# A change to a kernel

A Trainium2 kernel in Tile. Each change is traced through the code before it is run; then its result is given, and at the end why.

## The inputs

From the reference program:

~~~python
D_MODEL = 1024
BATCH = 1
SEQ = 1024
DEPTH = 1
HEAD_DIM = 64
RWKV_HEADS = 16
RWKV_DIM = RWKV_HEADS * HEAD_DIM
DECAY_LORA = 64
AAA_LORA = 64
GATE_LORA = 160
GN_EPS = HEAD_DIM * 1e-5
RWKV_IN = 3 * RWKV_DIM + DECAY_LORA + AAA_LORA + GATE_LORA
DIL_GROUPS = ((128, 1), (512, 4), (2048, 16))
HEADS_PER_GROUP = 4
ATTN_HEADS = 3 * HEADS_PER_GROUP
ATTN_DIM = ATTN_HEADS * HEAD_DIM
ATTN_OUT_DIM = HEADS_PER_GROUP * HEAD_DIM
IN_SPLITS = (RWKV_DIM, RWKV_DIM, RWKV_DIM, DECAY_LORA, AAA_LORA, GATE_LORA,
             ATTN_DIM, ATTN_DIM, ATTN_DIM, D_MODEL, D_MODEL)
N_IN = RWKV_IN + 3 * ATTN_DIM + 2 * D_MODEL
MEM_LEN = 256
XATTN_HEADS = 4
XATTN_HEAD_DIM = D_MODEL // XATTN_HEADS
FFN_DIM = 4 * D_MODEL
NORM_EPS = 1e-6
kernel_name = 'hybrid_rwkv7_dilated_alibi_gated'
_drawn_inputs = setup_inputs
def setup_inputs(seed: int = 0) -> dict:
    key = jax.random.key(seed)
    ks = jax.random.split(key, 32)
    f32 = jnp.float32
    nrm = lambda k, shape, scale: jax.random.normal(k, shape, f32) * scale
    L = DEPTH
    return {
        'x': jax.random.normal(ks[0], (BATCH, SEQ, D_MODEL), f32),
        'mem': jax.random.normal(ks[1], (BATCH, MEM_LEN, D_MODEL), f32),
        'norm_mix_g': 1.0 + nrm(ks[2], (L, D_MODEL), 0.02),
        'w_in': nrm(ks[3], (L, D_MODEL, N_IN), D_MODEL ** -0.5),
        'shift_mu': jax.random.uniform(ks[4], (L, RWKV_IN), f32),
        'w0': jax.random.uniform(ks[5], (L, RWKV_DIM), f32, -5.0, 1.0),
        'w2': nrm(ks[6], (L, DECAY_LORA, RWKV_DIM), 0.1),
        'a0': nrm(ks[7], (L, RWKV_DIM), 0.1),
        'a2': nrm(ks[8], (L, AAA_LORA, RWKV_DIM), 0.1),
        'g2': nrm(ks[9], (L, GATE_LORA, RWKV_DIM), GATE_LORA ** -0.5),
        'k_k': 0.85 + nrm(ks[10], (L, RWKV_DIM), 0.05),
        'k_a': 1.0 + nrm(ks[11], (L, RWKV_DIM), 0.05),
        'r_k': nrm(ks[12], (L, RWKV_HEADS, HEAD_DIM), 0.1),
        'gn_w': 1.0 + nrm(ks[13], (L, RWKV_DIM), 0.02),
        'gn_b': nrm(ks[14], (L, RWKV_DIM), 0.02),
        'p_rwkv': nrm(ks[15], (L, RWKV_DIM, D_MODEL), RWKV_DIM ** -0.5),
        'p_attn': nrm(ks[16], (L, ATTN_OUT_DIM, D_MODEL), ATTN_OUT_DIM ** -0.5),
        'w_out': nrm(ks[17], (L, D_MODEL, D_MODEL), D_MODEL ** -0.5),
        'norm_x_g': 1.0 + nrm(ks[18], (L, D_MODEL), 0.02),
        'norm_mem_g': 1.0 + nrm(ks[19], (L, D_MODEL), 0.02),
        'xa_wq': nrm(ks[20], (L, D_MODEL, D_MODEL), D_MODEL ** -0.5),
        'xa_wkv': nrm(ks[21], (L, D_MODEL, 2 * D_MODEL), D_MODEL ** -0.5),
        'xa_wo': nrm(ks[22], (L, D_MODEL, D_MODEL), D_MODEL ** -0.5),
        'norm_ffn_g': 1.0 + nrm(ks[23], (L, D_MODEL), 0.02),
        'ffn_w1': nrm(ks[24], (L, D_MODEL, FFN_DIM), D_MODEL ** -0.5),
        'ffn_w2': nrm(ks[25], (L, FFN_DIM, D_MODEL), FFN_DIM ** -0.5),
        'norm_final_g': 1.0 + nrm(ks[26], (D_MODEL,), 0.02),
    }
def setup_inputs(seed=0):
    import zlib
    import numpy as np
    out = dict(_drawn_inputs(seed))
    spreads = {}
    factors = {'norm_mix_g': 4.315,
     'w2': 3.72,
     'a0': 4.51,
     'k_k': 28.34,
     'k_a': 3.465,
     'gn_w': 34.568,
     'gn_b': 38.099,
     'norm_x_g': 8.0,
     'norm_mem_g': 8.0,
     'norm_ffn_g': 15.519,
     'norm_final_g': 7.811}
    for name, (base, spread) in spreads.items():
        noise = np.random.default_rng([zlib.crc32(name.encode()), seed]).standard_normal(out[name].shape)
        drawn = base * np.exp(spread * noise) if base else spread * noise
        out[name] = __import__('jax').numpy.asarray(drawn.astype(out[name].dtype))
    for name, factor in factors.items():
        out[name] = (out[name] * factor).astype(out[name].dtype)
    return out
~~~

## The kernel

This version passes the check below. Parts that the changes do not touch are left out, as marked.

~~~python
import math
from contextlib import ExitStack
import concourse.bass as bass
import concourse.tile as tile
from concourse import mybir
from concourse.masks import make_identity
from concourse._compat import with_exitstack
F32 = mybir.dt.float32
F32R = mybir.dt.float32r
AF = mybir.ActivationFunctionType
ALU = mybir.AluOpType
AX = mybir.AxisListType
PSUM = bass.MemoryType.PSUM
DRAM = bass.MemoryType.DRAM
P = 128
D = 1024
S = 1024
H2 = 512
NK = 8
CH = 64
RWKV_IN = 3360
ADIM = 768
# ... lines 23 to 35 left out
def hybrid_layer(ctx, tc, x, mem, norm_mix_g, w_in, shift_mu, w0, w2, a0, a2, g2, k_k, k_a, r_k, gn_w, gn_b,
# ... lines 37 to 42 left out
    def nm(s):
        cnt[0] += 1
        return f"{s}_{cnt[0]}"
    const = ctx.enter_context(tc.tile_pool(name="const", bufs=1, reuse_waits="tile"))
    dram = ctx.enter_context(tc.tile_pool(name="dram", bufs=1, space=DRAM))
    xscr = dram.tile([D, S], F32, name="xscr")
    yscr = dram.tile([D, S], F32, name="yscr")
    gdscr = dram.tile([160, S], F32, name="gdscr")
    yascr = dram.tile([256, S], F32, name="yascr")
    gtscr = dram.tile([2 * D, S], F32, name="gtscr")
    uscr = dram.tile([16 * 7 * P, H2], F32, name="uscr")
    oscr = [[dram.tile([S, 132], F32, name=f"oscr{a}{b}") for b in range(3)] for a in range(2)]
    rings = {}
    mms, wn = [], [0]
    wp = ctx.enter_context(tc.tile_pool(name="wp", bufs=3, reuse_waits="tile"))
    wq, wrp = [], []
    act = ctx.enter_context(tc.tile_pool(name="act", bufs=8, reuse_waits="tile"))
    rings["A"] = rings["B"] = act
# ... lines 61 to 64 left out
    ident = const.tile([P, P], F32, name="ident")
    make_identity(nc, ident)
# ... lines 67 to 81 left out
    def wload(src, nk, m, lo_eng):
        sv = src.rearrange("(k p) c -> p k c", p=P)
        hi, lo = [], []
        for k0 in range(0, nk, 4):
            kn = min(4, nk - k0)
            raw = wrp[-1].tile([P, kn, m], F32, tag="wr", name=nm("wr"))
# ... lines 88 to 90 left out
            h = pool.tile([P, kn, m], F32R, tag="wh", name=nm("wh"))
            nc.scalar.copy(h, raw)
# ... lines 93 to 97 left out
    def mm3(ps, w, acts):
        n = len(acts)
        for k, (h, l, (ah, al)) in enumerate(zip(*w, acts)):
# ... lines 101 to 103 left out
    def mm(ps, lhsT, rhs, start=True, stop=True):
        return nc.tensor.matmul(ps, lhsT, rhs, start=start, stop=stop)
    def split(hi, lo, src, lo_eng=None):
        nc.scalar.copy(hi, src)
# ... lines 108 to 113 left out
    def product(w, acts, evac, m=P, n=H2):
        pa = acc_tile()
        ps = pa[0:m, 0:n]
        for k, (h, l, (ah, al)) in enumerate(zip(*w, acts)):
# ... lines 118 to 124 left out
    def weave(*streams):
        live = [[t0 + (t1 - t0) * 0.5 / n, i, (t1 - t0) / n, g] for i, (g, n, t0, t1) in enumerate(streams)]
# ... lines 127 to 133 left out
    def chain(*gens):
        for g in gens:
            yield from g
    nT = [[act_pair("AB"[h]) for h in range(2)] for k in range(NK)]
    pacc = ctx.enter_context(tc.tile_pool(name="pacc", bufs=2, space=PSUM, reuse_waits="tile"))
# ... lines 139 to 141 left out
        return pacc.tile([P, H2], F32, tag="acc", name=nm("acc"))
    with tc.tile_pool(name="n0", bufs=1, side="right", reuse_waits="tile") as n0, \
            tc.tile_pool(name="n0w", bufs=3, side="right", reuse_waits="tile") as n0w, \
            tc.tile_pool(name="n0r", bufs=2, side="right", reuse_waits="tile") as n0r, \
            tc.tile_pool(name="n0p", bufs=2, space=PSUM, reuse_waits="tile") as n0p:
# ... lines 147 to 153 left out
        for base, src in ((V_GMIX, norm_mix_g[0]), (V_W0, w0[0]), (V_A0, a0[0]), (V_KK, k_k[0]), (V_KA, k_a[0]),
# ... lines 155 to 162 left out
        rsb = n0.tile([P, S], F32, name="rsb")
        def squares(half):
            for j in range(4):
                i = half * 4 + j
                sq = n0w.tile([P, D], F32, tag="sq", name=nm("sq"), bufs=4)
                if j % 2:
                    nc.scalar.activation(sq, xt[i], AF.Square, accum_out=ss[:, i:i + 1])
                else:
                    nc.vector.tensor_tensor_reduce(sq, xt[i], xt[i], scale=1.0, scalar=0.0, op0=ALU.mult, op1=ALU.add,
                                                   accum_out=ss[:, i:i + 1])
        def spread(half):
# ... lines 174 to 176 left out
            for j in range(4):
                i = half * 4 + j
                rb = n0w.tile([P, P], F32, tag="rb", name=nm("rb"), bufs=4)
                nc.vector.tensor_copy(rb, ss[:, i:i + 1].broadcast_to([P, P]))
                mm(pr[:, j * P:(j + 1) * P], rb, ident)
            nc.vector.tensor_copy(rsb[:, half * H2:(half + 1) * H2], pr)
        def tiles(half):
            for d in range(NK):
                pt = n0p.tile([P, H2], F32, tag="t", name=nm("pt"), bufs=4)
                for j in range(4):
                    nc.tensor.transpose(pt[:, j * P:(j + 1) * P], xt[half * 4 + j][:, d * P:(d + 1) * P], ident)
                xs = n0w.tile([P, H2], F32, tag="xs", name=nm("xs"))
                nc.scalar.copy(xs, pt)
                nc.sync.dma_start(xscr[d * P:(d + 1) * P, half * H2:(half + 1) * H2], xs)
                tm = n0w.tile([P, H2], F32, tag="tm", name=nm("tm"))
                nc.vector.scalar_tensor_tensor(tm, pt, vec[:, V_GMIX + d:V_GMIX + d + 1],
                                               rsb[:, half * H2:(half + 1) * H2], op0=ALU.mult, op1=ALU.mult)
                (nc.vector.tensor_copy if d % 2 else nc.scalar.copy)(nT[d][half][0], tm)
# ... lines 195 to 199 left out
        nc.tensor.transpose(pv[:, 0:V_N], vr[0:V_N, :], ident[0:V_N, 0:V_N])
# ... lines 201 to 206 left out
        nc.vector.tensor_scalar(omm, vec[:, 0:26], -1.0, 1.0, op0=ALU.mult, op1=ALU.add)
        nc.vector.tensor_scalar(mul2[:, 1:2], mul2[:, 0:1], -1.0, 1.0, op0=ALU.mult, op1=ALU.add)
        nc.vector.tensor_scalar_mul(vx[:, 0:16], vec[:, V_W0:V_W0 + 16], 0.5)
        nc.vector.tensor_scalar_mul(hka, vec[:, V_KA:V_KA + 8], 0.5)
        nc.vector.tensor_scalar(omhka, vec[:, V_KA:V_KA + 8], -0.5, 1.0, op0=ALU.mult, op1=ALU.add)
# ... lines 212 to 214 left out
    rA = rctx.enter_context(tc.tile_pool(name="rA", bufs=2, side="right", reuse_waits="tile"))
    def att_evac(unit, buf, j, half, ps):
# ... lines 217 to 225 left out
        (nc.vector.tensor_copy if j == 1 else nc.scalar.copy)(o, i)
    def att_buf():
        return rA.tile([P, 4, S], F32, tag="A", name=nm("f"))
    UNITS = [(pp, g) for pp in range(2) for g in (1, 2, 0)]
    with tc.tile_pool(name="ra", bufs=1, side="right", reuse_waits="tile") as ra, \
            tc.tile_pool(name="rb", bufs=2, side="right", reuse_waits="tile") as rb, \
            tc.tile_pool(name="rr", bufs=2, side="right", reuse_waits="tile") as rr, \
            tc.tile_pool(name="r3", bufs=3, side="right", reuse_waits="tile") as r3, \
            tc.tile_pool(name="pms", bufs=3, space=PSUM, reuse_waits="tile") as pms, \
            tc.tile_pool(name="psc", bufs=2, space=PSUM, reuse_waits="tile") as psc, \
            tc.tile_pool(name="py", bufs=1, space=PSUM, reuse_waits="tile") as py:
        wrp.append(rr)
        mskA = ra.tile([P, P], mybir.dt.bfloat16, name="mskA")
        nc.gpsimd.memset(mskA, 1.0)
        for b0 in (0, 64):
            nc.gpsimd.affine_select(mskA[b0:b0 + 64, 0:64], mskA[b0:b0 + 64, 0:64], pattern=[[1, 64]],
                                    compare_op=ALU.is_ge, fill=0.0, base=-1, channel_multiplier=-1)
            nc.gpsimd.affine_select(mskA[b0:b0 + 64, 64:128], mskA[b0:b0 + 64, 64:128], pattern=[[1, 64]],
                                    compare_op=ALU.is_ge, fill=0.0, base=0, channel_multiplier=-1)
# ... lines 245 to 250 stand in the diff
            nc.scalar.activation(dst, ps, AF.Identity, scale=om)
            nc.vector.scalar_tensor_tensor(dst[:, 1:H2], ps[:, 0:H2 - 1], mu, dst[:, 1:H2], op0=ALU.mult, op1=ALU.add)
            if half == 0:
                nc.vector.tensor_scalar_mul(carry, ps[:, H2 - 1:H2], mu)
            else:
                nc.vector.tensor_tensor(dst[:, 0:1], dst[:, 0:1], carry, op=ALU.add)
        def c3(ap):
            return ap.rearrange("p (c t) -> p c t", t=CH)
        def vc(o, p):
            return vec[:, o + p:o + p + 1]
        st = {}
# ... lines 262 to 266 left out
        def low_rank(blk):
            c0, m = ((3072, 128), (3200, 128), (3328, 32))[blk]
            carry = rb.tile([P, 1], F32, tag="carry", name=nm("carry"), bufs=4)
            mu, om = (mul2[:, 0:1], mul2[:, 1:2]) if blk == 2 else (vec[:, 24 + blk:25 + blk], omm[:, 24 + blk:25 + blk])
            def evac(half, ps):
                hs = slice(half * H2, (half + 1) * H2)
                gt = r3.tile([P, H2], F32, tag="gt", name=nm("gt"), bufs=GTB)
                if blk == 2:
                    t = r3.tile([P, H2], F32, tag="sl", name=nm("sl"), bufs=1)
                    nc.scalar.copy(t[0:m, :], ps[m:2 * m, :])
# ... lines 277 to 279 left out
                if blk == 0:
                    nc.scalar.activation(gt[0:64, :], gt[0:64, :], AF.Tanh)
                    nc.scalar.copy(WD[0:64, hs], gt[0:64, :])
                    nc.scalar.copy(AD[64:128, hs], gt[64:128, :])
# ... lines 284 to 287 left out
                else:
                    nc.scalar.activation(gt[0:m, :], gt[0:m, :], AF.Tanh, scale=0.5)
                    nc.gpsimd.tensor_scalar(gt[0:m, :], gt[0:m, :], 0.5, 0.5, op0=ALU.mult, op1=ALU.add)
# ... lines 291 to 294 left out
            elif blk == 1:
                yield from dense(w_in2[:, c0:c0 + m], evac, m)
            else:
                w = []
                for k0 in (0, 4):
                    raw = wrp[-1].tile([P, 4, m], F32, tag="wr", name=nm("wr"))
                    nc.sync.dma_start(raw, w_in2[:, c0:c0 + m].rearrange("(k p) c -> p k c", p=P)[:, k0:k0 + 4, :])
                    h = wp.tile([P, 4, 2 * m], F32R, tag="wh", name=nm("wh"))
                    nc.scalar.copy(h[:, :, 0:m], raw)
# ... lines 304 to 316 left out
        def gate(blk):
            def evac(half, ps):
                gt = r3.tile([P, H2], F32, tag="gt", name=nm("gt"), bufs=GTB)
                nc.scalar.activation(gt, ps, AF.Tanh, scale=0.5)
                nc.gpsimd.tensor_scalar(gt, gt, 0.5, 0.5, op0=ALU.mult, op1=ALU.add)
                nc.sync.dma_start(gtscr[blk * P:(blk + 1) * P, half * H2:(half + 1) * H2], gt)
            yield from dense(w_in2[:, GATE0 + blk * P:GATE0 + (blk + 1) * P], evac)
        def proj(p, cols="rkv"):
            if p not in st:
                st[p] = d = {"rkv": [{}, {}]}
                wa = [(rb if i else wrp[-1]).tile([P, 2, P], dt, tag=("wr", "wa1", "wa2")[i], name=nm("wa"), bufs=1 if i else None)
                      for i, dt in enumerate((F32, F32R, F32R))]
                for j, src in enumerate((w2, a2)):
                    for b0 in (0, 64):
                        nc.sync.dma_start(wa[0][b0:b0 + 64, j, :], src[0, :, p * P:(p + 1) * P])
                nc.scalar.copy(wa[1], wa[0])
                nc.gpsimd.tensor_tensor(wa[2], wa[0], wa[1].bitcast(F32), op=ALU.subtract)
                d["wa"] = wa[1:]
            d = st[p]
            for tg in cols:
                j = "rkv".index(tg)
                carry = rb.tile([P, 1], F32, tag="carry", name=nm("carry"), bufs=4)
                def evac(half, ps):
                    t = rb.tile([P, H2], F32, tag=tg, name=nm(tg), bufs=2)
                    shiftmix(ps, t, half, vec[:, 8 * j + p:8 * j + p + 1], omm[:, 8 * j + p:8 * j + p + 1], carry)
                    d["rkv"][half][tg] = t
                yield from dense(w_in2[:, j * D + p * P:j * D + (p + 1) * P], evac)
        def att_gen(unit, fb):
            fb.append(att_buf())
            buf = fb[0]
            for j in range(3):
                c0 = RWKV_IN + j * ADIM + (unit[1] * 4 + unit[0] * 2) * 64
                yield from dense(w_in2[:, c0:c0 + P], lambda half, ps: att_evac(unit, buf, j, half, ps))
        def block_sum(ps, src):
            hi = r3.tile([P, H2], F32R, tag="sp", name=nm("sp"), bufs=1)
            nc.scalar.copy(hi, src)
            lo = r3.tile([P, H2], F32R, tag="sl", name=nm("sl"), bufs=1)
            nc.vector.tensor_tensor(lo, src, hi.bitcast(F32), op=ALU.subtract)
            mm(ps, bones_r, hi, True, False)
            mm(ps, bones_r, lo, False, True)
        def heads():
            return [slice(64 * h, 64 * h + 64) for h in range(2)]
        def both(fn):
            ps = pms.tile([P, 8, CH], F32, tag="m", name=nm("po"))
            for c in range(8):
                for h, hh in enumerate(heads()):
                    mm(ps[hh, c, :], *fn(c, h, hh))
            return ps
        def prep_a(p, half):
            d = st[p]
            hs = slice(half * H2, (half + 1) * H2)
            r, k, v = [d["rkv"][half].get(x) for x in "rkv"]
            wah, wal = d["wa"]
            d[half] = e = {}
            psw = pms.tile([P, H2], F32, tag="m", name=nm("psw"))
            psa = pms.tile([P, H2], F32, tag="m", name=nm("psa"))
            mm(psw, wah[:, 0, :], WD[:, hs], True, False)
# ... lines 374 to 394 stand in the diff
            yield
            kk = sq
            nc.vector.tensor_scalar_max(kk, pss, 1e-24)
            nc.scalar.activation(kk, kk, AF.Ln, scale=2.0 ** 20)
            nc.scalar.activation(kk, kk, AF.Exp, bias=l2b, scale=-0.5)
            yield
            nc.vector.scalar_tensor_tensor(kk, k, vc(V_KK, p), kk, op0=ALU.mult, op1=ALU.mult)
            nc.vector.scalar_tensor_tensor(sg, ta, 1.0, cs, op0=ALU.add, op1=ALU.mult)
            yield
            nc.gpsimd.tensor_scalar(ta, ta, hka[:, p:p + 1], omhka[:, p:p + 1], op0=ALU.mult, op1=ALU.add)
            nc.vector.tensor_tensor(k, k, ta, op=ALU.mult)
            yield
        def prep_b(p, half):
            d = st[p]
# ... lines 409 to 418 stand in the diff
            yield
            nc.vector.scalar_tensor_tensor(bk[:, :, 0, :], c3(kk), 0.5, c3(sg), op0=ALU.mult, op1=ALU.mult)
            nc.vector.tensor_tensor(bk[:, :, 1, :], c3(k), c3(Gi), op=ALU.mult)
            yield
            nc.vector.tensor_tensor(ar[:, :, 1, :], c3(r), c3(G), op=ALU.mult)
            e["gC"] = gC = rb.tile([P, 8, 1], F32, tag="gC", name=nm("gC"), bufs=4)
            nc.vector.tensor_copy(gC, c3(G)[:, :, CH - 1:CH])
            yield
            if half == 0:
                d["A"] = A = rA.tile([P, 16, 2, P], F32, tag="A", name=nm("A"))
                d["Am"] = A.rearrange("p c h t -> p (c h) t")
            A = d["A"]
            for q in range(2):
                pas = [pms.tile([P, 4, P], F32, tag="m", name=nm("pa")) for _ in range(2)]
                def pa(i, h):
                    return mm(pas[h][:, i, :], bk[64 * h:64 * h + 64, q * 4 + i, :, :],
                              ar[64 * h:64 * h + 64, q * 4 + i, :, :])
                first = pa(0, 1)
                with tc.issue_after(first.ins):
                    pa(0, 0)
                    for i in range(1, 4):
                        for h in range(2):
                            pa(i, h)
                c0 = half * 8 + q * 4
                for h in range(2):
                    nc.vector.tensor_tensor(A[:, c0:c0 + 4, h, :], pas[h],
# ... lines 445 to 451 stand in the diff
            uvp = UV.rearrange("p (q e) f -> p q e f", e=2)
# ... lines 453 to 459 stand in the diff
                    nc.tensor.transpose(pb[:, i, :], bk[:, q * 4 + i, :, :], ident)
                nc.scalar.copy(BK[:, q * 4:q * 4 + 4, :], pb)
                yield
            ps = both(lambda c, h, hh: (d["Am"][64:128, half * 16 + 2 * c + h, 0:64], UV[64:128, c, hh]))
            for hh in heads():
                nc.scalar.copy(UV[0:64, :, hh], ps[hh])
            yield
        def prep_c(p, half):
            d = st[p]
            r, k, v = [d["rkv"][half].get(x) for x in "rkv"]
            nc.vector.scalar_tensor_tensor(r, r, vc(V_RK, p), k, op0=ALU.mult, op1=ALU.mult)
            yield
            psb = pms.tile([P, H2], F32, tag="m", name=nm("psb"))
            block_sum(psb, r)
            yield
            d[half]["bv"] = bv = rb.tile([P, H2], F32, tag="bv", name=nm("bv"), bufs=3)
            nc.vector.tensor_tensor(bv, psb, v, op=ALU.mult)
            nc.gpsimd.tensor_scalar(bv, bv, 1.0, vc(V_GB, p), op0=ALU.mult, op1=ALU.add)
            yield
        def after_scan():
            return tc.issue_after(dve[-1].ins) if dve else ExitStack()
        def solve(p):
            Am = st[p]["Am"]
            L = Am[64:128, :, 0:32]
            tmp = Am[64:128, :, 32:64]
            for b in range(2):
                q0 = 32 * b
                with after_scan():
                    nc.vector.transpose(L[q0:q0 + 32], Am[q0:q0 + 32, :, q0:q0 + 32].rearrange("p m t -> p t m"))
                yield
            for s in range(1, 31):
                n = 31 - s
                tv = tmp[:, 0:n, 0:s]
                with after_scan():
                    nc.vector.tensor_tensor(tv, L[:, s + 1:32, s:s + 1].broadcast_to([64, n, s]),
                                     L[:, s:s + 1, 0:s].broadcast_to([64, n, s]), op=ALU.mult)
                    nc.vector.tensor_tensor(L[:, s + 1:32, 0:s], L[:, s + 1:32, 0:s], tv, op=ALU.add)
                yield
# ... lines 498 to 504 stand in the diff
                q0 = 32 * b
                with after_scan():
                    nc.vector.transpose(Am[q0:q0 + 32, :, q0:q0 + 32].rearrange("p m t -> p t m"), L[q0:q0 + 32])
                yield
            st[p]["XP"] = XP
        def solve_pe(p):
            Am, XP = st[p]["Am"], st[p]["XP"]
            for g in range(2):
                gs = slice(g * 16, g * 16 + 16)
                pp = pms.tile([P, 16, 32], F32, tag="m", name=nm("pp"))
                for e in range(2):
                    with tc.issue_after(mms[-1].ins):
                        for m in range(8 * e, 8 * e + 8):
                            mm(pp[32:64, m, :], Am[0:32, g * 16 + m, 32:64], XP[0:32, g * 16 + m, :])
                    if e:
                        nc.scalar.copy(XP[32:64, gs, :], pp[32:64])
                    yield
            for g in range(2):
                gs = slice(g * 16, g * 16 + 16)
                px = pms.tile([P, 16, 32], F32, tag="m", name=nm("px"))
                for e in range(2):
                    with tc.issue_after(mms[-1].ins):
                        for m in range(8 * e, 8 * e + 8):
                            mm(px[0:32, m, :], XP[32:64, g * 16 + m, :], Am[32:64, g * 16 + m, 32:64])
                    if e:
                        nc.scalar.copy(Am[0:32, gs, 32:64], px[0:32])
                    yield
# ... lines 532 to 543 stand in the diff
            yield
            pu = both(lambda c, h, hh: (Am[0:64, m0 + 2 * c + h, 0:64], UV[0:64, c, hh]))
            for hh in heads():
                nc.scalar.copy(UV[0:64, :, hh], pu[hh])
            yield
            pw = both(lambda c, h, hh: (Am[0:64, m0 + 2 * c + h, 0:64], WT[:, c, hh]))
            Wm = Am[0:64, m0:m0 + 16, 0:64].rearrange("p (c h) t -> p c h t", h=2)
            for h, hh in enumerate(heads()):
# ... lines 552 to 599 stand in the diff
            yield
            nc.vector.scalar_tensor_tensor(y, pm, -1.0 / 64, y, op0=ALU.mult, op1=ALU.add)
            nc.scalar.activation(q, y, AF.Square)
            yield
            pvv = pms.tile([P, H2], F32, tag="m", name=nm("pvv"))
            block_sum(pvv, q)
            yield
            nc.scalar.activation(q, pvv, AF.Ln, bias=eps_g, scale=1.0 / 64)
            nc.scalar.activation(q, q, AF.Exp, scale=-0.5)
            yield
            nc.vector.scalar_tensor_tensor(y, y, vc(V_GW, p), q, op0=ALU.mult, op1=ALU.mult)
# ... lines 611 to 643 stand in the diff
        fbuf = fb[0]
    SLOPES = [2.0 ** (-8.0 * (h + 1) / 12.0) for h in range(12)]
    def hsl(half):
        return slice(half * H2, (half + 1) * H2)
    hp = ctx.enter_context(tc.tile_pool(name="hp", bufs=1, reuse_waits="tile"))
    hT = [[hp.tile([P, H2], F32, name=f"h{d}_{hf}") for hf in range(2)] for d in range(NK)]
    bt = ctx.enter_context(tc.tile_pool(name="bt", bufs=4, reuse_waits="tile"))
    wn[0] = 0
    wrp.append(ctx.enter_context(tc.tile_pool(name="wr", bufs=3, reuse_waits="tile")))
    wq.append(ctx.enter_context(tc.tile_pool(name="wq", bufs=1, reuse_waits="tile")))
    ones = hp.tile([P, P], F32, name="ones")
    nc.gpsimd.memset(ones, 1.0)
    with tc.tile_pool(name="ab", bufs=2, side="right", reuse_waits="tile") as ab, \
            tc.tile_pool(name="yt", bufs=2, side="right", reuse_waits="tile") as ytp, \
            tc.tile_pool(name="aps", bufs=2, space=PSUM, reuse_waits="tile") as aps, \
            tc.tile_pool(name="apt", bufs=2, space=PSUM, reuse_waits="tile") as apt, \
            tc.tile_pool(name="apo", bufs=2, space=PSUM, reuse_waits="tile") as apo:
# ... lines 661 to 666 left out
        def mixture(On, half):
            bs = slice(half * 4, half * 4 + 4)
# ... lines 669 to 677 left out
            for g in range(3):
                nc.vector.tensor_tensor(den[:, g], e[:, g], On[g][:, bs, 130:132], op=ALU.mult)
# ... lines 680 to 682 left out
            for g in range(3):
                nc.vector.tensor_tensor(e[:, g], e[:, g], den[:, 0], op=ALU.mult)
                og = On[g][:, bs, 0:128].rearrange("p b (h d) -> p b h d", h=2)
                nc.vector.tensor_tensor(og, og, e[:, g].unsqueeze(3).broadcast_to([P, 4, 2, 64]), op=ALU.mult)
# ... lines 687 to 689 left out
        def y_attn(O, pp, half):
            pt = apt.tile([P, 4, P], F32, tag="t", name=nm("pty"))
            for q in range(4):
                nc.tensor.transpose(pt[:, q, :], O[:, half * 4 + q, 0:128], ident)
            pt = pt.rearrange("p e t -> p (e t)")
            if pp == 0:
                yc = ab.tile([P, H2], F32, tag="yc", name=nm("yc"), bufs=1)
                nc.scalar.copy(yc, pt)
                nc.sync.dma_start(yascr[0:P, hsl(half)], yc)
            else:
                if half == 0:
                    yb = rA.tile([P, 8, H2], F32R, tag="A", name=nm("yaT"))
# ... lines 702 to 705 left out
        def attend(unit, buf):
# ... lines 707 to 709 left out
            V = buf[:, 3, :].rearrange("p (b f) -> p b f", f=P)
            bias = ab.tile([P, 2, 256], F32, tag="bias", name=nm("bias"), bufs=2)
            for h in range(2):
                nc.gpsimd.tensor_scalar(bias[:, h, :], Tab, -SLOPES[h0 + h] * DILS[g] * 8.0, 0.0,
                                        op0=ALU.mult, op1=ALU.add)
# ... lines 715 to 718 left out
            def turn(q):
                pt = apt.tile([P, 4, P], F32, tag="t", name=nm("ptv"))
                for e in range(4):
                    b = q * 4 + e
                    nc.tensor.transpose(pt[:, e, :], vF[:, b * P:(b + 1) * P], ident)
                nc.scalar.copy(V[:, q * 4:q * 4 + 4, :], pt)
# ... lines 725 to 729 left out
            def scores(b):
                prev = before(b)
                lo = 0 if prev is not None else 128
                sc[b] = sS = ab.tile([P, 2, 256], F32, tag="sS", name=nm("sS"), bufs=2)
                nm2 = ab.tile([P, 2], F32, tag="nm", name=nm("nm"), bufs=4)
                for h in range(2):
                    pS = aps.tile([P, 256], F32, tag="s", name=nm("pS"))
                    hh = slice(64 * h, 64 * h + 64)
                    qb = qF[hh, b * P:(b + 1) * P]
                    if prev == b - 1:
                        mm(pS, qb, kF[hh, prev * P:prev * P + 256])
                    else:
                        if prev is not None:
                            mm(pS[:, 0:128], qb, kF[hh, prev * P:prev * P + P])
                        mm(pS[:, 128:256], qb, kF[hh, b * P:b * P + P])
# ... lines 745 to 751 left out
            def values(b):
                prev, sS = before(b), sc[b]
                kts = (0, 1) if prev is not None else (1,)
                PT = ab.tile([P, 4, P], F32, tag="PT", name=nm("PT"))
                pT = apt.tile([P, 4, P], F32, tag="t", name=nm("pT"))
                for h in range(2):
                    for kt in kts:
                        nc.tensor.transpose(pT[:, h * 2 + kt, :], sS[:, h, kt * P:(kt + 1) * P], ident)
                if prev is not None:
                    (nc.scalar.copy if b % 2 else nc.vector.tensor_copy)(PT, pT)
# ... lines 762 to 765 left out
                for h in range(2):
                    hh = slice(64 * h, 64 * h + 64)
                    for kt in kts:
                        mm(pO[:, hh], PT[:, h * 2 + kt, :], V[:, b if kt else prev, hh], kt == kts[0], kt == 1)
                (nc.vector.tensor_copy if b % 2 else nc.scalar.copy)(Og[:, b, 0:128], pO)
# ... lines 771 to 805 left out
        def y_gate(half, k):
            hs = hsl(half)
            if k == 0:
# ... lines 809 to 814 left out
                for b0 in (0, 32, 64):
                    nc.sync.dma_start(gb[b0:b0 + 32, :], gdscr[128:160, hs])
                nc.scalar.copy(gh[0:96, 1, :], gb[0:96, :])
# ... lines 818 to 820 left out
            kc = slice(k * P, (k + 1) * P)
            gw = [ytp.tile([P, 2, P], dt, tag=f"g2{i}", name=nm("g2")) for i, dt in enumerate((F32, F32R))]
            wl = ytp.tile([P, P], F32R, tag="g2l", name=nm("g2l"))
            nc.sync.dma_start(gw[0][:, 0, :], g2[0, 0:128, kc])
            for b0 in (0, 32, 64):
                nc.sync.dma_start(gw[0][b0:b0 + 32, 1, :], g2[0, 128:160, kc])
            split(gw[1][:, 0, :], wl, gw[0][:, 0, :])
            nc.scalar.copy(gw[1][0:96, 1, :], gw[0][0:96, 1, :])
# ... lines 829 to 834 left out
            mm(pg, gw[1][:, 0, :], gh[:, 0, :], True, False)
            mm(pg, gw[1][:, 0, :], gl, False, False)
            mm(pg, wl, gh[:, 0, :], False, False)
            mm(pg, gw[1][0:96, 1, :], gh[0:96, 1, :], False, True)
            nc.vector.tensor_tensor(yr, pg, yr, op=ALU.mult)
# ... lines 840 to 843 left out
        def rwkv_out(half, d):
            dc = slice(d * P, (d + 1) * P)
            w = wload(p_rwkv[0][:, dc], NK, P, nc.gpsimd)
            gt = bt.tile([P, H2], F32, tag="nt", name=nm("g1"))
            nc.sync.dma_start(gt, gtscr[dc, hsl(half)])
            yield from product(w, yT[half], lambda ps: nc.vector.tensor_tensor(hT[d][half], ps, gt, op=ALU.mult))
        def att_proj(unit, bufs):
            bufs.append(att_buf())
            for j in range(3):
                c0 = RWKV_IN + j * ADIM + (unit[1] * 4 + unit[0] * 2) * 64
                w = wload(w_in2[:, c0:c0 + P], NK, P, nc.gpsimd)
# ... lines 855 to 857 left out
        for ui, unit in enumerate(UNITS):
# ... lines 859 to 862 left out
            else:
# ... lines 864 to 866 left out
                weave((chain(*fill), 96, 0, 100), (attend(unit, fbuf), 31, *A5))
    rings["C"] = ctx.enter_context(tc.tile_pool(name="actC", bufs=8, reuse_waits="tile"))
    pms = ctx.enter_context(tc.tile_pool(name="bpms", bufs=4, space=PSUM, reuse_waits="tile"))
    def ms_tile():
        return pms.tile([P, H2], F32, tag="m", name=nm("ms"))
# ... lines 872 to 876 left out
    def attn_out(half, d):
        dc = slice(d * P, (d + 1) * P)
# ... lines 879 to 881 left out
        def evac(ps):
            nc.vector.tensor_tensor(gt, ps, gt, op=ALU.mult)
# ... lines 884 to 887 left out
        yield from product(w, [yaT[k][half] for k in range(2)], evac)
    attn_load(0)
    attn_load(1)
    xtp = rctx.enter_context(tc.tile_pool(name="xt", bufs=2, side="right", reuse_waits="tile"))
    mts = []
    def mem_load(i):
        pcs = []
        s1 = xtp.tile([P, 4], F32, tag="st", name=nm("ms1"), bufs=4)
        for e in range(2):
            t = xtp.tile([P, H2], F32, tag=("pth", "ptl")[e], name=nm("mt"))
            nc.sync.dma_start(t, mem2[i * P:(i + 1) * P, e * H2:(e + 1) * H2])
            sq = bt.tile([P, H2], F32, tag="nt", name=nm("sq"))
            nc.scalar.activation(sq, t, AF.Square, accum_out=s1[:, e:e + 1])
            pcs.append(t)
        nc.vector.tensor_tensor(s1[:, 0:1], s1[:, 0:1], s1[:, 1:2], op=ALU.add)
        rstd_small(s1[:, 0:1], s1[:, 0:1], eps_n)
        for t in pcs:
            nc.vector.tensor_scalar_mul(t, t, s1[:, 0:1])
        mts.append(pcs)
    for d in range(NK):
        for _ in chain(rwkv_out(1, d), attn_out(0, d)):
# ... lines 909 to 911 left out
    def sq_accum(ssq, h, first):
        if first:
            nc.scalar.activation(ssq, h, AF.Square)
        else:
            sq = bt.tile([P, H2], F32, tag="nt", name=nm("sq"))
            nc.scalar.activation(sq, h, AF.Square)
            nc.vector.tensor_tensor(ssq, ssq, sq, op=ALU.add)
    def rms(ssq, got, ps_tile):
        ps = ps_tile()
        for j in range(4):
            mm(ps[:, j:j + 1], ssq[:, j * P:(j + 1) * P], ones[:, 0:1])
# ... lines 923 to 926 left out
        for j in range(4):
            nc.vector.tensor_scalar_mul(rs[:, j * P:(j + 1) * P], ident, rt[:, j:j + 1])
        yield
        pr = ps_tile()
        for j in range(4):
            mm(pr[:, j * P:(j + 1) * P], ones, rs[:, j * P:(j + 1) * P])
        nc.scalar.copy(rs, pr)
        got.append(rs)
        yield
    def norm_gen(ssq, res, half, gcol, ring):
# ... lines 937 to 939 left out
        for d in range(NK):
            t = bt.tile([P, H2], F32, tag="nt", name=nm("nt"))
            nc.vector.scalar_tensor_tensor(t, hT[d][half], vec[:, gcol + d:gcol + d + 1], rs, op0=ALU.mult,
                                           op1=ALU.mult)
# ... lines 944 to 947 left out
    xps = rctx.enter_context(tc.tile_pool(name="xps", bufs=2, space=PSUM, reuse_waits="tile"))
    kb = rA.tile([P, 8, 2, 256], F32R, tag="A", name=nm("KT"))
# ... lines 950 to 974 left out
        yield from product(w, mact, evac, n=256)
    def mem_v(cb):
        vf = vfs.pop(0)
        pt = ms_tile()
        cs = slice((cb - 8) * P, (cb - 7) * P)
# ... lines 980 to 1007 left out
    vb = rA.tile([P, 2, 2, D], F32R, tag="A", name=nm("VT"))
# ... lines 1009 to 1027 left out
    def xatt(q, half, oh):
# ... lines 1029 to 1039 left out
            st = xtp.tile([P, 4], F32, tag="st", name=nm("st"), bufs=4)
# ... lines 1041 to 1060 left out
        def values(hd, e):
            po = xps.tile([P, H2], F32, tag="o", name=nm("po"))
            cs = slice((hd * 2 + e) * P, (hd * 2 + e + 1) * P)
# ... lines 1064 to 1105 left out
        return fs.tile([P, H2], F32, tag="sg", name=nm("sg"), bufs=7)
# ... lines 1107 to 1117 left out
        h = pool.tile([P, 4, P], F32R, tag="wh", name=nm("wh"))
# ... lines 1119 to 1123 left out
        return wrp[-1].tile([P, 4, P], F32, tag="wr", name=nm("ws"))
    def weights(views, early=False):
        a = [None if early else f_raw(v) for v in views]
        c = {}
        def get(j):
            if j < 2:
                return f_split(f_raw(views[j]) if early else a[j])
            if not c:
                c[3], c[2] = f_sum(), f_sum()
                nc.vector.tensor_tensor(c[3], a[2], a[3], op=ALU.add)
                nc.vector.tensor_tensor(c[2], c[3], a[0], op=ALU.subtract)
            if j in (2, 3):
                return f_split(c[j])
            if j == 4:
                c[4] = f_sum()
                nc.vector.tensor_tensor(c[4], a[0], a[2], op=ALU.subtract)
                w = f_split(c[4])
                c[6] = f_sum()
                nc.vector.tensor_tensor(c[6], a[1], c[2], op=ALU.subtract)
                return w
            return f_split(a[3] if j == 5 else c[6])
# ... lines 1145 to 1157 left out
    def add(dst, a, b, eng=None):
        (eng or nc.vector).tensor_tensor(dst, a, b, op=ALU.add)
    def up_evac(p, st, j):
# ... lines 1161 to 1163 left out
        ps = st["p", j]
# ... lines 1165 to 1203 left out
        elif j == 6:
# ... lines 1205 to 1210 left out
            t1, t2, t4 = [staged() for _ in range(3)]
# ... lines 1212 to 1221 left out
        ps = st["p", j]
# ... lines 1223 to 1314 left out
    b0, made = [[], []], []
# ... lines 1316 to 1325 left out
        return dict(st={}, w=weights(views), evac=evac, **kw)
# ... lines 1327 to 1337 left out
    def finish(d, half):
# ... lines 1339 to 1342 left out
        sq = staged().rearrange("p (j c) -> p j c", j=4)
# ... lines 1344 to 1427 left out
~~~

## The check

Each version is built for the chip and then run in the instruction-level simulator with its race detector on. The run must end, and the outputs must be finite and agree with the reference within bounds. A version can fail by a data race, a semaphore race, a deadlock, NaN or inf, wrong values, a read of memory that it has not written, or a refusal by the build. The simulator fills memory that was never written with NaN and refuses most reads of bytes that still belong to an earlier tile. Tile gives a tile its slot at its first write; tiles of one tag take their slots in the order in which the code first writes them, while other ready work may be reordered; a deadlock over slots is found when the kernel is built.

## Change 1, to the kernel above

~~~diff
--- before.py
+++ after.py
@@ -245,6 +245,8 @@
         smask = ra.tile([P, H2], mybir.dt.uint8, name="smask")
         nc.gpsimd.memset(smask, 1)
         nc.gpsimd.memset(smask.rearrange("p (c t) -> p c t", t=CH)[:, :, 0:1], 0)
+        id2 = ra.tile([P, 1, CH], F32, name="id2")
+        nc.vector.tensor_tensor(id2[:, 0, :], ident[:, 0:CH], ident[:, CH:P], op=ALU.add)
         WD = ra.tile([P, S], F32R, name="WD")
         AD = ra.tile([P, S], F32R, name="AD")
         def shiftmix(ps, dst, half, mu, om, carry):
@@ -374,21 +376,21 @@
             mm(psa, wah[:, 1, :], AD[:, hs], True, False)
             mm(psw, wal[0:64, 0, :], WD[0:64, hs], False, True)
             mm(psa, wal[64:128, 1, :], AD[64:128, hs], False, True)
-            e["sg"] = sg = r3.tile([P, H2], F32, tag="t0", name=nm("sg"), bufs=1)
+            e["sg"] = sg = r3.tile([P, H2], F32, tag="t0", name=nm("sg"), bufs=2)
             nc.scalar.activation(sg, psw, AF.Tanh, bias=hw0[:, p:p + 1], scale=0.5)
-            tt = r3.tile([P, 2, H2], F32, tag="t3", name=nm("ta"), bufs=2)
-            e["ta"], e["kk"] = ta, sq = tt[:, 0, :], tt[:, 1, :]
+            ta = r3.tile([P, H2], F32, tag="ta", name=nm("ta"), bufs=2)
+            e["kk"] = sq = r3.tile([P, H2], F32, tag="kk", name=nm("kk"), bufs=2)
             nc.scalar.activation(ta, psa, AF.Tanh, bias=ha0[:, p:p + 1], scale=0.5)
             yield
             nc.vector.tensor_scalar_add(sg, sg, 1.0)
-            cs = r3.tile([P, H2], F32, tag="t1", name=nm("cs"), bufs=1)
+            cs = r3.tile([P, H2], F32, tag="t1", name=nm("cs"), bufs=2)
             nc.vector.tensor_tensor_scan(cs, smask, sg, 0.0, op0=ALU.mult, op1=ALU.add)
             nc.scalar.activation(sq, k, AF.Square, scale=vc(V_KK, p))
             yield
             pss = pms.tile([P, H2], F32, tag="m", name=nm("pss"))
             block_sum(pss, sq)
             yield
-            e["G"] = G = r3.tile([P, H2], F32, tag="t2", name=nm("G"), bufs=1)
+            e["G"] = G = r3.tile([P, H2], F32, tag="t2", name=nm("G"), bufs=2)
             nc.scalar.activation(G, cs, AF.Exp, scale=-0.5 * CDEC)
             nc.scalar.activation(cs, cs, AF.Exp, scale=0.5 * CDEC)
             e["Gi"] = cs
@@ -409,10 +411,10 @@
             e = d[half]
             r, k, v = [d["rkv"][half].get(x) for x in "rkv"]
             sg, kk, G, Gi = e["sg"], e["kk"], e["G"], e["Gi"]
-            ara = r3.tile([P, 2, 8, CH], F32, tag="ar", name=nm("ar"), bufs=3)
+            ara = r3.tile([P, 2, 8, CH], F32, tag="ar", name=nm("ar"), bufs=2)
             e["ara"], e["ar"] = ara, ara.rearrange("p e c t -> p c e t")
             ar = e["ar"]
-            bk = r3.tile([P, 8, 2, CH], F32, tag="bk", name=nm("bk"), bufs=1)
+            bk = r3.tile([P, 8, 2, CH], F32, tag="bk", name=nm("bk"), bufs=2)
             nc.vector.scalar_tensor_tensor(ar[:, :, 0, 1:CH], c3(kk)[:, :, 1:CH], -1.0, c3(G)[:, :, 0:CH - 1],
                                            op0=ALU.mult, op1=ALU.mult)
             nc.vector.tensor_scalar_mul(ar[:, :, 0, 0:1], c3(kk)[:, :, 0:1], -1.0)
@@ -445,7 +447,7 @@
                                             mskA.unsqueeze(1).broadcast_to([P, 4, P]), op=ALU.mult)
                 yield
             nc.vector.tensor_tensor(bk, bk, gC.unsqueeze(3).broadcast_to([P, 8, 2, CH]), op=ALU.mult)
-            e["UV"] = UV = rb.tile([P, 8, P], F32, tag="UV", name=nm("UV"), bufs=3)
+            e["UV"] = UV = rb.tile([P, 8, P], F32, tag="UV", name=nm("UV"), bufs=2)
             pvt = pms.tile([P, 4, P], F32, tag="m", name=nm("pvt"))
             for q in range(4):
                 nc.tensor.transpose(pvt[:, q, :], v[:, q * P:(q + 1) * P], ident)
@@ -453,7 +455,7 @@
             nc.scalar.copy(uvp[64:128, :, 0, :], pvt[0:64])
             nc.vector.tensor_copy(uvp[64:128, :, 1, :], pvt[64:128])
             yield
-            e["BK"] = BK = rb.tile([P, 8, P], F32, tag="BK", name=nm("BK"), bufs=3)
+            e["BK"] = BK = rb.tile([P, 8, P], F32, tag="BK", name=nm("BK"), bufs=2)
             for q in range(2):
                 pb = pms.tile([P, 4, P], F32, tag="m", name=nm("pb"))
                 for i in range(4):
@@ -498,7 +500,7 @@
             lf = Am.rearrange("p m t -> p (m t)")
             with after_scan():
                 nc.vector.memset(lf[64:128, 0:32 * (P + 1) - P:P + 1], 1.0)
-                XP = r3.tile([64, 32, 32], F32, tag="t3", name=nm("XP"), bufs=2)
+                XP = r3.tile([64, 32, 32], F32, tag="XP", name=nm("XP"), bufs=1)
                 nc.vector.transpose(XP[0:32].rearrange("p m s -> p s m"), L[0:32].rearrange("p t s -> p s t"))
             yield
             for b in range(2):
@@ -532,12 +534,16 @@
         def post(p, half):
             d = st[p]
             Am = d["Am"]
-            ar, UV, BK = [d[half][x] for x in ("ar", "UV", "BK")]
+            ar, UV, BK, gC = [d[half][x] for x in ("ar", "UV", "BK", "gC")]
             m0 = half * 16
+            if half == 0:
+                d["S"] = rA.tile([P, 2, 4, 8, CH], F32, tag="A", name=nm("S"))
+            St = d["S"][:, half]
+            nc.gpsimd.tensor_tensor(St[:, 0], id2.broadcast_to([P, 8, CH]), gC.broadcast_to([P, 8, CH]), op=ALU.mult)
             pt = pms.tile([P, 4, P], F32, tag="m", name=nm("paT"))
             for q in range(4):
                 nc.tensor.transpose(pt[:, q, :], d[half]["ara"][:, 0, 2 * q:2 * q + 2, :], ident)
-            WT = r3.tile([64, 8, P], F32, tag="WT", name=nm("WT"), bufs=1)
+            WT = r3.tile([64, 8, P], F32, tag="bk", name=nm("WT"), bufs=2)
             wtp = WT.rearrange("p (q e) f -> p q e f", e=2)
             nc.scalar.copy(wtp[:, :, 0, :], pt[0:64])
             nc.vector.tensor_copy(wtp[:, :, 1, :], pt[64:128])
@@ -552,48 +558,42 @@
                 (nc.vector.tensor_copy if h else nc.scalar.copy)(Wm[:, :, h, :], pw[hh])
             yield
             ps = both(lambda c, h, hh: (Am[0:64, m0 + 2 * c + h, 0:64], BK[0:64, c, hh]))
-            nc.scalar.copy(ar[:, :, 0, :], ps)
+            nc.vector.tensor_tensor(St[:, 0], St[:, 0], ps, op=ALU.add)
+            yield
+            ps = both(lambda c, h, hh: (BK[:, c, hh], UV[:, c, hh]))
+            nc.scalar.copy(St[:, 2], ps)
             yield
             ps = both(lambda c, h, hh: (Am[0:64, m0 + 2 * c + h, 0:64], Am[0:64, m0 + 2 * c + h, 64:128]))
-            nc.vector.tensor_tensor(ar[:, :, 1, :], ar[:, :, 1, :], ps, op=ALU.add)
+            nc.vector.tensor_tensor(St[:, 1], ar[:, :, 1, :], ps, op=ALU.add)
+            yield
+            ps = both(lambda c, h, hh: (UV[:, c, hh], Am[:, m0 + 2 * c + h, 64:128]))
+            nc.scalar.copy(St[:, 3], ps)
             yield
         def scan(p, half):
             d = st[p]
-            Am = d["Am"]
-            ar, UV, BK, gC = [d[half][x] for x in ("ar", "UV", "BK", "gC")]
-            Z = d.get("Z")
+            St = d["S"][:, half]
             pY = py.tile([P, H2], F32, tag="y", name=nm("pY"))
             d["y", half] = pY
+            if half == 0:
+                d["Z"] = rb.tile([P, CH], F32, tag="Z", name=nm("Z"), bufs=3)
+                nc.gpsimd.memset(d["Z"], 0.0)
             for c in range(8):
-                m0 = half * 16 + c * 2
-                cs = slice(c * CH, (c + 1) * CH)
-                Zn = None
+                Z = d["Z"]
                 if half == 0 or c < 7:
                     pz = psc.tile([P, CH], F32, tag="s", name=nm("pz"))
                     for hh in heads():
-                        mm(pz[hh, :], BK[:, c, hh], UV[:, c, hh], True, Z is None)
-                    if Z is not None:
-                        for hh in heads():
-                            mm(pz[hh, :], ar[hh, c, 0, :], Z[hh, :], False, True)
-                    Zn = rb.tile([P, CH], F32, tag="Z", name=nm("Z"), bufs=4)
-                    if Z is None:
-                        dve.append(nc.vector.tensor_copy(Zn, pz))
-                    else:
-                        dve.append(nc.vector.scalar_tensor_tensor(Zn, Z, gC[:, c, :], pz, op0=ALU.mult, op1=ALU.add))
-                for h, hh in enumerate(heads()):
-                    mm(pY[hh, cs], UV[:, c, hh], Am[:, m0 + h, 64:128], True, Z is None)
-                if Z is not None:
-                    for hh in heads():
-                        mm(pY[hh, cs], Z[hh, :], ar[hh, c, 1, :], False, True)
+                        mm(pz[hh, :], St[hh, 0, c, :], Z[hh, :])
+                    d["Z"] = rb.tile([P, CH], F32, tag="Z", name=nm("Z"), bufs=3)
+                    dve.append(nc.vector.tensor_tensor(d["Z"], pz, St[:, 2, c, :], op=ALU.add))
+                for hh in heads():
+                    mm(pY[hh, c * CH:(c + 1) * CH], Z[hh, :], St[hh, 1, c, :])
                 yield
-                Z = Zn
-            d["Z"] = Z
         def gnorm(p, half):
             pY = st[p]["y", half]
             bv = st[p][half]["bv"]
-            tt = r3.tile([P, 2, H2], F32, tag="t3", name=nm("y"), bufs=2)
-            y, q = tt[:, 0, :], tt[:, 1, :]
-            nc.scalar.copy(y, pY)
+            y = r3.tile([P, H2], F32, tag="y", name=nm("y"), bufs=1)
+            q = r3.tile([P, H2], F32, tag="ta", name=nm("q"), bufs=2)
+            nc.vector.tensor_tensor(y, pY, st[p]["S"][:, half, 3].rearrange("p c t -> p (c t)"), op=ALU.add)
             yield
             pm = pms.tile([P, H2], F32, tag="m", name=nm("pm"))
             block_sum(pm, y)
@@ -611,33 +611,37 @@
             nc.gpsimd.tensor_tensor(y, y, bv, op=ALU.add)
             nc.sync.dma_start(yscr[p * P:(p + 1) * P, half * H2:(half + 1) * H2], y)
             yield
-        W = dict(sp=(0, 10), po=(11, 24), s0=(24, 38), s1=(39, 56), g0=(40, 52), g1=(60, 72),
-                 a0=(0, 12), b0=(13, 27), c0=(27, 32), a1=(14, 28), b1=(36, 50), c1=(43, 48), so=(52, 96))
+        W = dict(sp=(0, 9), po=(8, 26), s0=(28, 42), s1=(43, 60), g0=(45, 57), g1=(62, 74),
+                 b0=(18, 32), c0=(32, 37), b1=(27, 41), c1=(41, 46), so=(42, 96), a0=(62, 78), a1=(76, 94))
+        W0 = dict(b0=(20, 34), c0=(34, 39), b1=(30, 44), c1=(44, 49), so=(45, 90), a0=(68, 82), a1=(80, 96))
         GD = [4, 1, 1, 1, 1, 1, 1, 4, 2]
         gates, fb = iter(range(16)), []
         for _ in chain(low_rank(0), proj(0, "kr")):
             pass
         for p in range(-1, 8):
             sts = []
+            V = W if p >= 0 else W0
             DN = [gate(next(gates)) for _ in range(GD[p + 1])]
             n = len(DN)
             if p < 0:
                 DN = [proj(0, "v"), low_rank(1), low_rank(2)] + DN
                 n += 3
+                sts += [(prep_a(0, 0), 7, 0, 16), (prep_a(0, 1), 7, 14, 30)]
+            cut = 100
             if p < 6:
-                DN.append(proj(p + 2))
-                n += 3
+                cut = 42 if p >= 0 else 50
+                sts.append((proj(p + 2, "krv"), 48, cut, 100))
+                sts += [(prep_a(p + 2, 0), 7, *V["a0"]), (prep_a(p + 2, 1), 7, *V["a1"])]
             if p == 7:
                 DN.append(att_gen(UNITS[0], fb))
                 n += 3
-            sts.append((chain(*DN), 16 * max(n, 1), 0, 100))
+            sts.append((chain(*DN), 16 * max(n, 1), 0, cut))
             if p < 7:
-                sts += [(prep_a(p + 1, 0), 7, *W["a0"]), (prep_b(p + 1, 0), 9, *W["b0"]),
-                        (prep_c(p + 1, 0), 3, *W["c0"]),
-                        (prep_a(p + 1, 1), 7, *W["a1"]), (prep_b(p + 1, 1), 9, *W["b1"]),
-                        (prep_c(p + 1, 1), 3, *W["c1"]), (solve(p + 1), 35, *W["so"])]
+                sts += [(prep_b(p + 1, 0), 9, *V["b0"]), (prep_c(p + 1, 0), 3, *V["c0"]),
+                        (prep_b(p + 1, 1), 9, *V["b1"]), (prep_c(p + 1, 1), 3, *V["c1"]),
+                        (solve(p + 1), 35, *V["so"])]
             if p >= 0:
-                sts += [(solve_pe(p), 8, *W["sp"]), (chain(post(p, 0), post(p, 1)), 10, *W["po"]),
+                sts += [(solve_pe(p), 8, *W["sp"]), (chain(post(p, 0), post(p, 1)), 14, *W["po"]),
                         (scan(p, 0), 8, *W["s0"]), (scan(p, 1), 8, *W["s1"]),
                         (gnorm(p, 0), 6, *W["g0"]), (gnorm(p, 1), 6, *W["g1"])]
             weave(*sts)
~~~

### Trace

1. Hunks in order.
 - `id2`: new `[P,1,CH]` F32 tile in `ra`, 256 bytes per partition, the sum of the two column halves of `ident`.
 - `prep_a`: tags `t0`, `t1`, `t2` go from 1 to 2 buffers; `t3` is split into `ta` and `kk`, 2 buffers each.
 - `prep_b`: `ar` goes 3 to 2, `bk` 1 to 2, `UV` and `BK` 3 to 2.
 - `solve`: `XP` gets its own tag with 1 buffer.
 - `post`: new tile `S` in pool `rA` under tag `A`; `WT` moves to tag `bk`; two more products per half; results go to `St`.
 - `scan`: reads `St` only; `Z` starts at zero and has 3 buffers.
 - `gnorm`: `y` gets its own tag, `q` shares `ta`, and `St[:,3]` is added.
 - Schedule: new windows, `prep_a` moves one weave earlier, `post` is counted as 14 steps, and `proj` runs in the order "krv".

2. Does the space grow? Per partition, in KiB: `t0`, `t1`, `t2` add 6; `t3` removes 8; `ta` and `kk` add 8; `ar` removes 4; `bk` adds 4; `XP` adds 4; `WT` removes 4; `y` adds 2; `UV` and `BK` remove 8. The sum is 0. `id2` adds 256 bytes and `Z` loses 256. `S` is 2*4*8*64*4 bytes = 16 KiB, equal to `A` (16*2*128*4). The total does not move, so space raises no refusal.

3. Is `id2` the right seed? Row r of `ident[:,0:64] + ident[:,64:128]` has its one at r mod 64. For each head this is a 64x64 identity, and times `gC` it is the diagonal decay. `St[:,0]` is built on GpSimd from SBUF operands only; the Trainium skill's bar on GpSimd touching PSUM is respected. The products from `both` are then added or copied by VectorE or copied by ScalarE, with one PSUM input each. The operands are legal.

4. Are names written before reads? `prep_a(0,0)` starts before `v` of pair 0 exists, but it fetches by `.get` and its printed lines use `k` only; `proj(0,"kr")` has run beforehand. `prep_a(1,·)` is woven at p=-1 in windows starting at 68, after `proj(1)` ends at 50. `d["S"]` is made in `post` half 0 before the scan. `gC` comes from `prep_b`. These names resolve.

5. How many tiles of tag `A` must live at once? The pool is `rA = ... bufs=2`. The order of first writes is A(0) in weave -1, then in weave 0 S(0) in `post(0,0)` and A(1) in `prep_b(1,0)`. A(0) and S(0) fill both slots. S(0) is read by `scan(0,1)` in window 43 to 60 and by `gnorm(0,1)` in 62 to 74, and `gnorm(0,1)` reads the `St[:,3]` that the last product of `post(0,1)` writes, so it cannot free a slot before that product. A(1) therefore must take A(0)'s slot, and needs every reader of A(0) finished. The last readers are in `post(0,1)`. Which comes first in the code order, those readers or A(1)?

6. Count the segments of `post`: transposes and `WT`; `pu`; `pw`; the `BK` product; the `BK`,`UV` product; the `Am`,`Am` product; the `UV`,`Am` product. That is 7 per half, 14 for the chain, which agrees with the constant. The `weave` line gives step i the time t0 + (t1-t0)*(i+0.5)/n. With `po=(8,26)`, step 11 is at 22.79, step 12 at 24.07, step 13 at 25.36. Step 12 is the `Am`,`Am` product of half 1, and step 13 is `mm(UV[...], Am[:, m0+2c+h, 64:128])`, the last read of A(0).

7. Count `prep_b`: first `ar`; `bk`; second `ar` with `gC`; q=0; q=1; `UV`; two `BK` turns; the last product: 9, agreeing with its constant. With `b0=(18,32)`, q=0 is at 18+14*3.5/9 = 23.44, q=1 at 25.00, and the next at 26.56. The rest of the body of `weave` is left out; the printed keys give this order.

8. So the code order around there is: q=0 of `prep_b(1,0)` (23.44), `post` step 12 (24.07), q=1 (25.00), `post` step 13 (25.36). Being later in code is not by itself fatal, since other ready work may pass the blocked VectorE write. Can `post` step 13 in fact pass?

9. It needs a PSUM tile from `both`: `pms.tile(..., tag="m")`, with `pms` at `bufs=3`. Follow tag `m`:
 - q=0 takes two `pas` tiles. They are emptied only by `tensor_tensor(A[:, c0:c0+4, h, :], pas[h], ...)`, which is A(1)'s first write and waits for A(0)'s slot. Two of three slots are held.
 - Step 12 takes the third slot; it is evacuated to `St[:,1]`, which lives in S(0), and is freed.
 - q=1 takes that slot for `pas[1]` (`first = pa(0, 1)`). Its evacuation also goes into A(1). `pas[0]` of q=1 finds no slot.
 - Step 13's tile is behind both in the order of tag `m`, and no slot is free in any case.

10. Does some other line free one? The three held tiles are all waiting on A(1), A(1) waits on A(0)'s release, and the release waits on step 13, which waits for an `m` slot. `scan` uses `psc` and `py`, so it offers no `m` slot, and other streams only take more of tag `m`. Could step 13 overtake q=1? Tiles of one tag are first written in code order, so it cannot. The circle is closed: it exists for every p from 0 to 6, first at p=0. Weave -1 has no `post`, so nothing stops before that.

11. Did the earlier version have it? There tag `A` held A(p) and A(p+1) in this phase, with no `S`, so A(p+1) had its own slot. The new tenant `S` makes the difference.

12. Remaining places. `WT` in tag `bk`: two `WT` tiles in weave 0 come before bk(1,0) at 18.78; the second `WT` is last read by `pw` of half 1, step 9 at 20.21, and the first by step 2, so slots come free in order. `XP` with one buffer: XP(p) is read by `solve_pe` in 0 to 9, and the next is written inside 42 to 96. `Z` with 3 buffers: each value is read only in the trip after its write. `BK` and `UV` with 2 buffers: UV(1,0) is written after step 13 in code at 26.56, so its slot follows the last `post` read. None of these comes earlier than the circle.

13. Weighing. The arithmetic looks consistent: decay plus product in `St[:,0]`, and additive terms in `St[:,2]` and `St[:,3]`. The one fault found is a slot circle between tag `A` (2 slots) and tag `m` (3 slots), and it does not depend on the schedule chosen, since first writes follow code order. It would be met while the kernel is built, before any value is computed. The forecast is a deadlock over slots; the main doubt is the unseen body of `weave`, as q=1 leads step 13 by only 0.36.

Verdict before the run: it deadlocks (chance of passing: 6 in 100).

### Result

The version deadlocked.

~~~text
DeadlockException: Deadlock detected!
Tile A_351_2112 (needed by I-2123, InstTensorTensor from kernel.py::446) is waiting for a slot of tag 'A' of pool 'rA' (bufs=2); all of that tag's slots are held by A_200_1029, S_331_1877.
Tile pa_355_2146 (needed by I-2149, InstMatmult from kernel.py::105) is waiting for a slot of tag 'm' of pool 'pms' (bufs=3); all of that tag's slots are held by pa_352_2113, pa_353_2114, pa_356_2147.
Tile sp_412_2412 (needed by I-2413, InstTensorCopy from kernel.py::354) is waiting for a slot of tag 'sp' of pool 'r3' (bufs=1); all of that tag's slots are held by sp_382_2292.
Tile r_475_2736 (needed by I-2737, InstActivation from kernel.py::253) is waiting for a slot of tag 'r' of pool 'rb' (bufs=2); all of that tag's slots are held by r_302_1676, r_467_2666.
Tile wh_497_2864 (needed by I-2865, InstTensorCopy from kernel.py::92) is waiting for a slot of tag 'wh' of pool 'wp' (bufs=3); all of that tag's slots are held by wh_478_2743, wh_481_2749, wh_494_2858.
Tile wr_576_3458 (needed by I-3459, InstDMACopy from kernel.py::88) is waiting for a slot of tag 'wr' of pool 'rr' (bufs=2); all of that tag's slots are held by wa_572_3448, wr_496_2862.
Tile wa_573_3449 (needed by I-3455, InstTensorCopy from kernel.py::334) is waiting for a slot of tag 'wa1' of pool 'rb' (bufs=1); all of that tag's slots are held by wa_401_2385.
Tile acc_489_2811 (needed by I-2812, InstMatmult from kernel.py::118) is waiting for a slot of tag 'acc' of pool 'pacc' (bufs=2); all of that tag's slots are held by acc_468_2674, acc_483_2753.
Tile v_488_2803 (needed by I-2804, InstActivation from kernel.py::253) is waiting for a slot of tag 'v' of pool 'rb' (bufs=2); all of that tag's slots are held by v_317_1746, v_319_1779.
If the tiles on a line above must be live at the same time, raise bufs= for their tag or give some of them another tag.
  line 1428, in kernel: with tile.TileContext(nc) as tc:
~~~

## Trying a fix

Steps 9 and 10 hold: `A_351` waits behind `A_200` and `S_331`, while `pa_352`, `pa_353` and `pa_356` fill tag `m` and `pa_355` waits. The repair must place all of `post` before q=0 of `prep_b`; `po=(8, 26)` is the line at fault, and both buffer counts can stay.

~~~diff
--- before.py
+++ after.py
@@ -612,5 +612,5 @@
             nc.sync.dma_start(yscr[p * P:(p + 1) * P, half * H2:(half + 1) * H2], y)
             yield
-        W = dict(sp=(0, 9), po=(8, 26), s0=(28, 42), s1=(43, 60), g0=(45, 57), g1=(62, 74),
+        W = dict(sp=(0, 9), po=(8, 23), s0=(28, 42), s1=(43, 60), g0=(45, 57), g1=(62, 74),
                  b0=(18, 32), c0=(32, 37), b1=(27, 41), c1=(41, 46), so=(42, 96), a0=(62, 78), a1=(76, 94))
         W0 = dict(b0=(20, 34), c0=(34, 39), b1=(30, 44), c1=(44, 49), so=(45, 90), a0=(68, 82), a1=(80, 96))
~~~

With 14 steps in (8, 23), `post` ends at key 22.46, before q=0 at 23.44, so no `pas` tile can block the last reader of the old `A`. It still starts at 8.54, after `solve_pe` at 8.44, and the second `WT` at 16.04 precedes `bk` at 18.78. Space is unchanged. The tight spots are `bv`, whose fourth tile waits for `gnorm` while holding one `m` slot, and the single `py` slot; neither appears to close a circle. Chance of passing: 84 in 100.

The patched version passed the check.

The run confirms that `po=(8, 23)` cures the fault; it was not run on a chip. All buffers and the other windows stay; the overlap of `post` with the `prep_b` turns shrinks. "must place all of `post` before q=0" is too strong: step 13 ahead of q=1 would leave it the third slot. "`bk` at 18.78" is the `ar` step; `bk` comes at 20.33. The keys rest on the left-out body of `weave`.

## Why change 1 failed

The rule that decides is the setup's: tiles of one tag are first written in code order, so a reader whose PSUM tile comes later in its tag cannot pass an earlier tile of that tag that has no slot, here because every slot is held by tiles that wait for that reader. While one slot was free, step 12 did pass the two `pas` tiles of q=0. Before change 1, tag `A` had no `S` in it, and the new `A` had a slot of its own in this phase.

On a chip. The build stops while the instructions are being ordered, so no program exists and nothing reaches a chip.

The trace in hindsight. The forecast was right, by the right cause. Step 9 decided it, down to `first = pa(0, 1)` leaving `pas[0]` waiting.

Three statements are false. Step 4 says that `proj(1)` ends at 50. The entry `(proj(p + 2, "krv"), 48, cut, 100)` with `cut` at 50 starts it there and ends it at 100. The names still resolve, because "krv" puts k first: if each column takes 16 of the 48 counted steps, k's last step is at 66.15, before the first step of `prep_a(1,0)` at 69.

Step 12 says "come before bk(1,0) at 18.78"; that is the first `ar` step. `bk` is first written after the next `yield`, at 18+14*1.5/9 = 20.33. The order claimed still holds.

Step 13 says that the circle "does not depend on the schedule chosen". It depends on the windows: the patched version changes only `po`, to (8, 23), and passes. What cannot undo it is the reordering of ready work within that code order.

Steps 7 to 10 rest on the left-out body of `weave`, as steps 7 and 13 admit; both results agree with the printed keys. The run shows the circle at p=0 only; for p from 1 to 6 it is reasoned from the same windows.

To carry over. When a new tile joins a full tag, place the last readers of the tile it displaces against the next first write in code order. Then check that PSUM tiles waiting on that write leave a slot for those readers.
